# A change to a kernel

A Trainium2 kernel in Tile. Each change is traced through the code before it is run; then its result is given, and at the end why.

## The inputs

From the reference program:

~~~python
D_MODEL = 1024
BATCH = 1
SEQ = 1024
DEPTH = 2
GRID_W = 64
CTX_LEN = 256
EPS = 1e-6
D_FF = 4 * D_MODEL
D_FOURIER = D_MODEL // 2
FOURIER_GROUPS = 4
FOURIER_CH = D_FOURIER // FOURIER_GROUPS
D_SSM = D_MODEL - D_FOURIER
SSM_GROUP = 16
SSM_GROUPS = D_SSM // SSM_GROUP
SSM_STATE = 64
DT_MIN = 0.001
DT_MAX = 0.1
DA_HEAD_DIM = 64
DA_V_DIM = 2 * DA_HEAD_DIM
DA_HEADS = D_MODEL // DA_V_DIM
ROPE_THETA = 10000.0
Q_BLOCK = 128
N_EVEN = (DEPTH + 1) // 2
N_ODD = DEPTH // 2
kernel_name = "hybrid_fourier_s5_diffattn_prefix_dit"
F32 = jnp.float32
_first_inputs = setup_inputs
_narrow_inputs = setup_inputs
~~~

The reference program's inputs, by name, type and shape:

~~~text
x: float32 [1, 1024, 1024]
c: float32 [1, 1024]
ctx: float32 [1, 256, 1024]
c_ctx: float32 [1024]
norm1_g: float32 [2, 1024]
norm2_g: float32 [2, 1024]
ada_w: float32 [2, 1024, 6144]
ada_b: float32 [2, 6144]
mlp_w1: float32 [2, 1024, 4096]
mlp_w2: float32 [2, 4096, 1024]
ev_w_in: float32 [1, 1024, 1024]
ev_w_out: float32 [1, 1024, 1024]
ssm_a_re: float32 [1, 2, 32, 64]
ssm_a_im: float32 [1, 2, 32, 64]
ssm_log_dt: float32 [1, 2, 32]
ssm_b_re: float32 [1, 2, 32, 64, 16]
ssm_b_im: float32 [1, 2, 32, 64, 16]
ssm_c_re: float32 [1, 2, 32, 16, 64]
ssm_c_im: float32 [1, 2, 32, 16, 64]
ssm_d: float32 [1, 512]
ssm_w_glu: float32 [1, 512, 512]
ssm_b_glu: float32 [1, 512]
od_w_in: float32 [1, 1024, 3072]
od_w_out: float32 [1, 1024, 1024]
od_q_norm: float32 [1, 64]
od_k_norm: float32 [1, 64]
od_lambda: float32 [1, 4, 64]
od_head_norm: float32 [1, 128]
~~~

## The kernel

This version passes the check below. Parts that the changes do not touch are left out, as marked.

~~~python
import math
import numpy as np
import concourse.bass as bass
import concourse.tile as tile
from concourse import mybir
from concourse.masks import make_identity
F32 = mybir.dt.float32
F32R = mybir.dt.float32r
I32 = mybir.dt.int32
AF = mybir.ActivationFunctionType
ALU = mybir.AluOpType
AX = mybir.AxisListType
D = 1024
SEQ = 1024
CTX = 256
# ... lines 16 to 27 left out
    for _ in range(3):
# ... lines 29 to 35 left out
ALL = [(0, 512), (512, 512), (1024, 256)]
# ... lines 37 to 40 left out
    def v(self, *shape, p=(0, 128), o=0):
        n = int(np.prod(shape))
        a = self.t[p[0]:p[1], o:o + n]
        if len(shape) > 1:
            names = "abcdefg"[:len(shape)]
            a = a.rearrange("p (%s) -> p %s" % (" ".join(names), " ".join(names)),
                            **{c: s for c, s in zip(names[1:], shape[1:])})
        return a
# ... lines 49 to 54 left out
class Ring:
    def __init__(self, pool, name, bufs, n, dt):
        self.pool, self.name, self.n, self.dt, self.bufs, self.i = pool, name, n, dt, bufs, 0
    def next(self, dt=None):
        self.i += 1
        return Buf(self.pool.tile([128, self.n], dt or self.dt, name=f"{self.name}_{self.i}", tag="t"), self.n)
    def v(self, *shape, **kw):
        return self.next().v(*shape, **kw)
# ... lines 63 to 67 left out
    def v(self, *shape):
        return self.places.pop(0)
# ... lines 70 to 72 left out
    def v(self, *shape):
        r = self.rings[self.i // self.k % len(self.rings)]
        self.i += 1
        return r.v(*shape)
def Turn(buf, n, o=0):
    i = [-1]
    def slot():
        i[0] = (i[0] + 1) % n
        return buf.v(1024, o=o + 1024 * i[0])
    return slot
def weave(*gens):
    gens = list(gens)
    while gens:
        for g in list(gens):
            try:
                next(g)
            except StopIteration:
                gens.remove(g)
        yield
class Stream:
    def __init__(self, k):
        self.k, self.src, self.raw, self.tiles, self.held = k, [], {}, {}, {}
        self.nl = self.ns = self.ng = self.nd = 0
        self.limit, self.eng = None, ("a", "p")
        self.extra, self.depth, self.turn = [], 2, 0
    def add(self, ap, ring="W"):
        self.src.append((ap, ring))
    def load(self):
        if self.nl < min(len(self.src), self.limit or len(self.src)):
            self.turn = (self.turn + 1) % (3 + len(self.extra))
            v = self.k.R.v(1024) if self.turn < 3 else self.extra[self.turn - 3]
            self.k.nc.sync.dma_start(out=v, in_=self.src[self.nl][0])
            self.raw[self.nl] = v
            self.nl += 1
# ... lines 107 to 109 left out
        while self.ns in self.raw and self.room():
# ... lines 111 to 122 left out
        self.held[name] = self.held.get(name, 0) + 1
        self.k.split(self.raw.pop(i), t.v(2, 1024)[:, 0], t.v(2, 1024)[:, 1], self.eng[0], elo or self.eng[1])
        self.tiles[i] = t
        self.ns += 1
        self.load()
    def get(self, *shape):
        i = self.ng
        while self.ns <= i:
            self.split()
        self.ng += 1
        return self.tiles.pop(i).v(2, *shape)
    def done(self, n=1, elo=None):
        for _ in range(n):
            self.held[self.src[self.nd][1]] -= 1
            self.nd += 1
        self.ahead(elo)
class Kern:
    def __init__(self, tc, I, out, dbg=None):
        self.tc, self.nc, self.I, self.out, self.dbg = tc, tc.nc, I, out, dbg or {}
        self.uid = 0
        self.bg, self.small, self.put_off = [], [], False
    def _pool(self, name, bufs, side):
        self.uid += 1
        return self.tc.alloc_tile_pool(name=f"{name}{self.uid}", bufs=bufs,
                                       side={"L": "left", "R": "right"}[side], reuse_waits="tile")
# ... lines 148 to 150 left out
    def ring(self, name, bufs, n, r=False, side="L"):
# ... lines 152 to 179 left out
    def later(self, key, gen):
        self.bg.append((key, gen))
    def step(self, n=1):
        for _ in range(n):
            while self.bg:
                try:
                    next(self.bg[0][1])
                    break
                except StopIteration:
                    self.bg.pop(0)
# ... lines 190 to 194 left out
    def flush(self):
        while self.bg:
            self.step()
    def go(self, gen, n=None):
        while n is None or n > 0:
            try:
                next(gen)
            except StopIteration:
                break
            n = None if n is None else n - 1
# ... lines 205 to 216 left out
    def drip(self, n=1):
        for _ in range(min(n, len(self.small))):
            self.small.pop(0)()
# ... lines 220 to 222 left out
    def tt(self, o, a, b, op):
        self.vec_op(self.nc.vector.tensor_tensor, out=o, in0=a, in1=b, op=op)
# ... lines 225 to 240 left out
        mm(ps, lhsT=lh, rhs=rh, start=first, stop=False)
        mm(ps, lhsT=lh, rhs=rl, start=False, stop=False)
        mm(ps, lhsT=ll, rhs=rh, start=False, stop=last)
# ... lines 244 to 248 left out
        for t0, n in LAT:
# ... lines 250 to 257 left out
        for _ in range(3):
# ... lines 259 to 270 left out
    def norm_scale(self, acc, n, wait, gap):
        nc, m = self.nc, n // 128
        for _ in range(wait):
            yield
        ps = self.pb()
# ... lines 276 to 288 left out
        for _ in range(gap):
# ... lines 290 to 312 left out
    def norm(self, layer, which, t0, n, acc, wait=1, gap=2):
        yield from self.norm_scale(acc, n, wait, gap)
        y, last = self.rs, None
        for d in range(9):
            if d < 8:
                cur = self.norm_apply(layer, which, t0, n, y, d)
                next(cur)
            if d:
                next(last, None)
                self.ready[t0] = d
            last = cur
            yield
    def setup(self):
        nc, I = self.nc, self.I
        self.pp = None
        self.psum_std()
        self.spare, self.ready, self.alt = (5, 6), {}, True
# ... lines 330 to 344 left out
        small = a(40)
# ... lines 346 to 349 left out
        self.W, self.R = self.ring("W", 3, 2048, True), self.ring("R", 3, 1024)
        self.E, self.S = self.ring("E", 5, 512), self.ring("S", 6, 32)
        self.wring = {"W": [self.W, 3]}
        self.ws = Stream(self)
# ... lines 354 to 367 left out
    def mod_col(self, layer, j, cond):
        return self.modc[:, layer, cond, j, :]
    def fin_mod(self, layer, j, conds=(0, 1)):
        if j % 3 == 1:
            w = j // 3
            for c in conds:
                o, g = self.scl[:, layer, w, c, :], self.vec[:, 16 * w + 8 * layer:16 * w + 8 * layer + 8]
                self.nc.gpsimd.tensor_scalar(out=o, in0=self.mod_col(layer, j, c), scalar1=1.0, scalar2=None,
                                             op0=ALU.add)
                self.ptt(o, o, g, ALU.mult)
    def ada_dve(self, layer):
        nc, I = self.nc, self.I
        for chunk in range(24):
            conds = (0, 1) if chunk < 8 else (0,)
            n = len(conds)
            acc = self.Y.v(2, 256)
            for kh in range(2):
                w = self.R.v(4, 256)
                nc.sync.dma_start(out=w, in_=I["ada_w"][layer, 512 * kh:512 * kh + 512,
# ... lines 387 to 389 left out
                for k in range(4):
                    for c in conds:
                        s = self.cs[:, 4 * kh + k, c:c + 1]
                        if kh + k == 0:
                            self.ts(acc[:, c], w[:, k], s, ALU.mult)
                        else:
                            self.stt(acc[:, c], w[:, k], s, acc[:, c], ALU.mult, ALU.add)
# ... lines 397 to 401 left out
            for j in range(2):
                for c in conds:
                    nc.tensor.matmul(ps[:, 2 * j + c:2 * j + c + 1], lhsT=acc[:, c, 128 * j:128 * j + 128],
# ... lines 405 to 407 left out
            for c in conds:
                self.tt(self.modc[:, layer, c, chunk // 4, d0:d0 + 2], ps[:, c:c + 3:2],
                        self.adab[:, layer, 2 * chunk:2 * chunk + 2], ALU.add)
            if chunk % 4 == 3:
                self.fin_mod(layer, chunk // 4, conds)
            yield
    def exp_small(self, o, x, tmp):
        ts, tt, stt = self.ts, self.tt, self.stt
# ... lines 416 to 426 left out
        tt(k, k, z, ALU.subtract)
# ... lines 428 to 430 left out
    def cexp_small(self, o, x_re, x_im, tmp):
        ts, tt, stt = self.ts, self.tt, self.stt
        e, k, r, z, s, c, b, w = tmp[:8]
        n = len(self.small)
        self.exp_small(e, x_re, tmp[8:])
        first, n = self.cut(n), len(self.small)
        ts(k, x_im, 2.0 / math.pi, ALU.mult, 12582912.0, ALU.add)
        ts(k, k, -12582912.0, ALU.add)
        for i, q in enumerate(PIO2):
            stt(r, k, -q, x_im if i == 0 else r, ALU.mult, ALU.add)
        tt(z, r, r, ALU.mult)
        m = len(self.small)
# ... lines 443 to 446 left out
        sine, m = self.cut(m), len(self.small)
# ... lines 448 to 451 left out
        self.small += self.merge(sine, self.cut(m))
# ... lines 453 to 458 left out
        tt(r, c, s, ALU.subtract)
        tt(r, r, w, ALU.mult)
        tt(s, s, r, ALU.add)
        tt(c, c, r, ALU.subtract)
# ... lines 463 to 470 left out
        self.small += self.merge(first, self.cut(n))
        tt(o[0], e, c, ALU.mult)
        tt(o[1], e, s, ALU.mult)
    def ada_load(self, layer, j, k, slot):
        w = slot()
        self.nc.sync.dma_start(out=w, in_=self.I["ada_w"][layer, 128 * k:128 * k + 128, 1024 * j:1024 * j + 1024])
        return w
    def ada_pe(self, layer, j, slot, ahead, w=None, then=None):
        nc, w = self.nc, [] if w is None else w
        while len(w) < ahead:
            w.append(self.ada_load(layer, j, len(w), slot))
        yield
        for k in range(8):
            for c in range(2):
                q = 32 * (2 * (k % 2) + c)
                nc.tensor.matmul(self.PS[7][q:q + 2], lhsT=self.cs[:, k], rhs=w[k][:, 512 * c:512 * c + 512],
                                 start=k < 2, stop=k >= 6)
            if k % 2:
                for _ in range(2):
                    if len(w) < 8:
                        w.append(self.ada_load(layer, j, len(w), slot))
                    elif then:
                        then[1].append(self.ada_load(layer, then[0], len(then[1]), slot))
                yield
        row = self.E.v(512)
        nc.scalar.copy(row[0:98], self.PS[7][0:98])
        yield
        pt = self.PS[7]
        for b in range(4):
            nc.tensor.transpose(pt[:, 128 * b:128 * b + 98], row[0:98, 128 * b:128 * b + 128], self.ident[0:98, 0:98])
        m = self.S.v(2, 2, 2, 4)
        for c in range(2):
            nc.scalar.copy(m[:, :, :, c], pt.rearrange("p (b k h x) -> p k h b x", k=2, h=2, x=32)[..., c])
        yield
        for c in range(2):
            o = self.modc[:, layer, c, j].rearrange("p (h b) -> p h b", h=2)
            self.ptt(o, m[:, 0, :, c], m[:, 1, :, c], ALU.add)
            self.ptt(o, o, self.adab[:, layer, 8 * j:8 * j + 8].rearrange("p (h b) -> p h b", h=2), ALU.add)
        self.fin_mod(layer, j)
    def ssm_params(self, par, e, t):
        nc, tt = self.nc, self.tt
        sm = [e[:, i] for i in range(14)]
        pw = self.pwb.v(9, 2, 32)
        dt, xr, xi = sm[0:3]
        self.exp_small(dt, par[:, 2], sm[3:6])
        tt(xr, par[:, 0], dt, ALU.mult)
        tt(xi, par[:, 1], dt, ALU.mult)
        self.cexp_small((pw[:, 1, 0], pw[:, 1, 1]), xr, xi, sm[3:14])
        nc.gpsimd.memset(pw[:, 0, 0], 1.0)
        nc.gpsimd.memset(pw[:, 0, 1], 0.0)
        f0, f1 = (self.bpb.v(32, o=32 * i) for i in range(2))
        m, t0, q = sm[3:6]
        t1 = pw[:, 1, 1]
        tt(m, par[:, 0], par[:, 0], ALU.mult)
        tt(t0, par[:, 1], par[:, 1], ALU.mult)
        tt(m, m, t0, ALU.add)
        self.vec_op(nc.vector.reciprocal, out=m, in_=m)
        self.ts(t0, pw[:, 1, 0], -1.0, ALU.add)
        tt(f0, t0, par[:, 0], ALU.mult)
        tt(q, t1, par[:, 1], ALU.mult)
        tt(f0, f0, q, ALU.add)
        tt(f0, f0, m, ALU.mult)
        tt(f1, t1, par[:, 0], ALU.mult)
        tt(q, t0, par[:, 1], ALU.mult)
        tt(f1, f1, q, ALU.subtract)
        tt(f1, f1, m, ALU.mult)
# ... lines 537 to 548 stand in the diff
        self.ts(self.CA[:, :, 0, 1], a8[:, 1], -1.0, ALU.mult)
        self.vcopy(self.CA[:, :, 1, 0], a8[:, 1])
    def ssm_bbar(self, B):
        F0, F1 = (self.bpb.v(32, o=32 * i).unsqueeze(2).to_broadcast([128, 32, 16]) for i in range(2))
        bb, tt = self.bbb.v(2, 32, 16), self.tt
        for r in range(2):
            t = self.E.v(32, 16)
            tt(bb[:, r], F0, B[:, r], ALU.mult)
            tt(t, F1, B[:, 1 - r], ALU.mult)
            tt(bb[:, r], bb[:, r], t, ALU.add if r else ALU.subtract)
    def ssm_w(self, c, pool, T):
        tt = self.ptt if pool else self.tt
        Wb = self.Wr.next()
        for d in range(2):
            for g0 in (0, 2):
                col = d * 16 + 4 * c + g0
                def pq(r):
                    if d == 0:
                        return self.pwb.raw(r * 32 + col, [[1, 2], [64, 9], [0, 16]])
                    return self.pwb.raw(8 * 64 + r * 32 + col, [[1, 2], [-64, 9], [0, 16]])
                def cv(r):
                    return self.cb.raw(r * 512 + col * 16, [[16, 2], [0, 9], [1, 16]])
                for i, op in ((0, ALU.subtract), (1, ALU.add)):
                    o = Wb.v(2, 9, 16, o=1168 * i + 592 * d + 144 * g0)
                    tt(o, pq(0), cv(i), ALU.mult)
                    t = T()
# ... lines 575 to 589 stand in the diff
            for ri in range(2):
                nc.scalar.activation(out=self.bpb.raw(256 * ri + 16 * gg, [[128, 2], [32, 4], [1, 16]], p=q),
                                     in_=bb.raw(512 * ri + 64 * c, [[256, 2], [16, 4], [1, 16]], p=q),
                                     func=AF.Copy, scale=1.0 - 2.0 * ri)
        yield
        ps = self.bank(4)
        for d in range(2):
            for ri in range(2):
                for gp in range(4):
                    o = 1168 * ri + 608 * d + 144 * gp
                    nc.tensor.matmul(ps[32 * gp:32 * gp + 32, 128 * d:128 * d + 128], lhsT=BP[:, ri, d, gp],
                                     rhs=Wb.v(128, o=o), start=ri == 0, stop=ri == 1)
        yield
        Kb = self.E.next()
        K = Kb.v(240)
        nc.scalar.copy(K[:, 0:128], ps[:, 128:256])
        nc.scalar.copy(K[:, 128:240], ps[:, 16:128])
        self.tt(K[:, 112:128], K[:, 112:128], ps[:, 0:16], ALU.add)
        self.tt(K[:, 112:128], K[:, 112:128], self.dd[:, c], ALU.add)
        nc.sync.dma_start(out=self.Md[c], in_=Kb.raw(112, [[-16, 8], [1, 128]]))
        yield
    def ssm_v(self, c, d, pool):
        col, tt = d * 16 + 4 * c, self.ptt if pool else self.tt
# ... lines 613 to 616 left out
        def bv(ri):
            return self.bbb.raw(ri * 512 + col * 16, [[16, 4], [1, 16], [0, 8]])
        V, T = self.Vr.v(2, 4, 16, 8), self.E.v(4, 16, 8)
        for r in range(2):
            tt(V[:, r], pv(0), bv(r), ALU.mult)
            tt(T, pv(1), bv(1 - r), ALU.mult)
            tt(V[:, r], V[:, r], T, ALU.add if r else ALU.subtract)
# ... lines 624 to 632 left out
        return VT
    def proj_cm(self, w, t0, n, every=8):
        ps = self.bank(0, 1, 2, 3)[:, :n]
        hh, hl = self.hv(t0, n)
        for k in range(8):
            self.mm3(ps, w[:, 0, k], w[:, 1, k], hh[:, k], hl[:, k], k == 0, k == 7)
            if k % every == every - 1:
                self.step()
        return ps
    def proj_parts(self, w, t0, n, end):
        ps = self.bank(0, 1, 2, 3)[:, :n]
        hh, hl = self.hv(t0, n)
        for k in range(8):
            self.mm3(ps, w[:, 0, k], w[:, 1, k], hh[:, k], hl[:, k], k == 0, k == 7)
            if k == 7:
# ... lines 648 to 663 stand in the diff
        j0 = 33 + t0 // 8 if t0 < SEQ else 0
        nc.scalar.copy(z[:, :, j0:j0 + n // 8], ps.rearrange("p (c s) -> p s c", s=8))
        if t0 == SEQ:
            nc.gpsimd.memset(z[:, :, 32:33], 0.0)
            nc.sync.dma_start(out=self.ud[ct], in_=z)
    def load_u(self, ring, c, half):
        u = ring.v(4, NC)
        self.nc.sync.dma_start(out=u, in_=self.ud[c].rearrange("(g h) s j -> (h s) g j", g=8)[:, 4 * half:4 * half + 4])
        return u
    def states_in(self, c, d, VT, U):
        nc = self.nc
        for gp in range(4):
            ps = self.bank(4, 5, 6)
            o = ps[:, 0:2 * NC].rearrange("p (r j) -> p r j", r=2)
            for ri in range(2):
# ... lines 679 to 685 left out
        at = lambda d, i: d * L + 32 * i
# ... lines 687 to 711 left out
    def f_proj(self, ct, w):
        nc, zp, z = self.nc, self.zp[ct], {}
        P, M = zp.v(640), zp.v(640, o=640)
        for t0, n in ALL:
            ps = self.proj_cm(w, t0, n, 4)
            z[t0] = self.E.v(n)
            nc.scalar.copy(z[t0], ps)
            if t0 == SEQ:
                nc.gpsimd.tensor_copy(self.zc[:, 1, ct:ct + 1], z[t0][:, 0:1])
            elif t0 == 0:
                nc.gpsimd.tensor_copy(self.zc[:, 0, ct:ct + 1], z[t0][:, 0:1])
            if t0 == 512:
                a, b = z[0], z[512]
                for o, op in ((P, ALU.add), (M, ALU.subtract)):
                    self.ptt(o[:, 0:511], a[:, 1:512], b[:, 511:0:-1], op)
                    self.ptt(o[:, 511:512], b[:, 0:1], b[:, 0:1], op)
            if t0 == SEQ:
                a = z[SEQ]
                for o, op in ((P, ALU.add), (M, ALU.subtract)):
                    self.ptt(o[:, 512:640], a[:, 1:129], a[:, 255:127:-1], op)
            yield
    def fourier(self):
        nc, I = self.nc, self.I
        Zc, Z, cm, small = self.Zcb.v(2, 4, 64), self.Zb.v(4, 2, 4, 64), self.cmb.v(128), self.zc
        jobs = [("dft_s", 0, (4,), 129, 1024, 1152), ("dft_l", 0, range(4), 257, 0, 768),
                ("dft_l", 1, range(4), 257, 256, 512)]
        tables = [(I[name][kb, lt] if name == "dft_l" else I[name], n) for name, kb, lts, n, _, _ in jobs
                  for lt in lts]
        loaded = []
        def load(i):
            if i < len(tables):
                loaded.append(self.R.v(2, tables[i][1]))
                nc.sync.dma_start(out=loaded[i], in_=tables[i][0])
        load(0)
        load(1)
        self.load_x()
        for t in (4, 0, 1, 2, 3):
            ps = self.bank(0, 1, 2, 3)
            for g in range(4):
                o = ps[:, 128 * g:128 * g + 128]
                P, M = self.zp[g].v(640), self.zp[g].v(640, o=640)
# ... lines 753 to 758 left out
        ps, quad = self.bank(4, 5, 6), (0, 64, 32, 96)
        for v in range(2):
            for p in range(2):
                for j in range(2):
                    nc.tensor.matmul(ps[64 * j:64 * j + 64, 2 * v + p:2 * v + p + 1], lhsT=cm[:, 0:64],
                                     rhs=small[:, v, 2 * p + j:2 * p + j + 1], start=True, stop=True)
            for g, q in enumerate(quad):
                nc.tensor.matmul(ps[q:q + 1, 4 + v:5 + v], lhsT=small[:, v, g:g + 1], rhs=cm[:, 64:65],
                                 start=True, stop=True)
        zb, zr = self.zb[:, 0:4], self.zb[:, 4:6]
        for v, s in enumerate((SC_LAT, SC_CTX)):
# ... lines 770 to 773 left out
        for job, (name, _, lts, n, t0, m0) in enumerate(jobs):
            P0, Q0, P1, Q1, R = [self.bank(0, 1, 2, 3, 4, 5, 6, 7) for _ in range(5)]
            PQ = ((P0, Q0), (P1, Q1))
            for lt in lts:
# ... lines 778 to 782 left out
                for g, q in enumerate(quad):
                    nc.tensor.matmul(R[q:q + 1, :n], lhsT=z[:, 1, g, 0:1], rhs=w[:, 0], **fl)
                load(i + 2)
                i += 1
            v, m = int(job == 0), n - 1
            r64, e = self.R.v(n), [self.E.v(n) for _ in range(4)]
# ... lines 789 to 792 left out
            nc.scalar.activation(out=r64[0:97], in_=R[0:97, :n], func=AF.Identity, bias=zr[0:97, v:v + 1])
            yield
            pairs = []
            for p in range(2):
                (a, d), s = e[2 * p:2 * p + 2], self.E.v(n)
                tt = self.tt if job == 2 else self.ptt
                tt(s, a, d, ALU.add)
                tt(d, a, d, ALU.subtract)
                pairs.append((d, s))
            for p, (d, s) in enumerate(pairs):
                self.mirror(2 * p, d, s, m, t0, m0, "p")
                yield
            for p, (d, s) in enumerate(pairs):
# ... lines 806 to 814 left out
    def out_f(self):
        for i in range(4):
            w = self.ws.get(2, 4, 128)
            for e in range(2):
                d = 2 * i + e
                for t0, n in ALL:
                    ps = self.bank(0, 1, 2, 3)[:, :n]
                    for k in range(4):
                        self.mm3(ps, w[:, 0, e, k], w[:, 1, e, k], self.yF[:, 0, k, t0:t0 + n],
                                 self.yF[:, 1, k, t0:t0 + n], k == 0, k == 3)
                        if k == 1:
                            self.step()
                    x = self.xv(t0, n)[:, d]
                    self.stt(x, ps, self.mod_col(0, 2, 0 if t0 < SEQ else 1)[:, d:d + 1], x, ALU.mult, ALU.add)
                    self.step()
            self.ws.done(elo="v")
    def out_loads(self, u):
        nc, (c, h) = self.nc, divmod(u, 2)
        U, W, M = self.load_u(self.Ur, c, h), self.Wo.v(2, 512), self.Mo.v(4, 128)
        nc.sync.dma_start(out=W, in_=self.Wd[c].rearrange("p (d x) -> p d x", d=2)[:, :, 512 * h:512 * h + 512])
        nc.sync.dma_start(out=M, in_=self.Md[c].rearrange("(g h) s j -> (h s) g j", g=8)[:, 4 * h:4 * h + 4])
        return U, W.rearrange("p d (g e t) -> p d g e t", g=2, e=2), M
    def ssm_out(self, yS):
# ... lines 838 to 843 left out
        def gather(i):
            b = Ho.next()
# ... lines 846 to 851 left out
        for i in range(16):
            u, gp = divmod(i, 2)
            if gp == 0:
                (U, W, M), G = ld.pop(0), Go.v(4, NC)
            h, ps = H.pop(0), self.bank(4, 5, 6)
            for gg in range(2):
                o = ps[:, NC * gg:NC * gg + NC]
                nc.tensor.matmul(o, lhsT=M[:, 2 * gp + gg], rhs=U[:, 2 * gp + gg], start=True, stop=False)
                for d in range(2):
                    nc.tensor.matmul(o, lhsT=W[:, d, gp, gg], rhs=h[:, gg, d], start=False, stop=d == 1)
            if gp and u < 6:
                ld.append(self.out_loads(u + 2))
            if i < 14:
                H.append(gather(i + 2))
# ... lines 866 to 875 left out
        self.hbufs = [self.buf("hl", 8192, True) for _ in range(2)]
        h0, h1 = self.hbufs
        yS.update({0: h0.v(2, 4, 512), 512: h0.v(2, 4, 512, o=4096), SEQ: h1.v(2, 4, CTX, o=4096)})
        self.yr = self.ring("yt", 2, 8 * NC)
        for c in range(4):
# ... lines 881 to 883 left out
            for t0, n in ALL[2:] + LAT:
                j0 = 33 + t0 // 8 if t0 < SEQ else 0
# ... lines 886 to 888 left out
    def glu(self, yS, yG):
        nc = self.nc
        w = [self.ws.get(2, 4, 128) for _ in range(2)]
        for t0, n in ALL[2:] + LAT:
            for co in range(4):
# ... lines 894 to 897 left out
                s, y = self.E.v(n), self.E.v(n)
# ... lines 899 to 902 left out
                if t0 == SEQ and co == 3:
                    self.ws.ahead()
                self.step()
                if t0 == 512 and co % 2:
                    self.ws.done()
    def out_s(self, yG, hook):
        nc, W, late = self.nc, {}, []
        for t0, n in MIX:
            for i in range(4):
                if i not in W:
                    W[i] = self.ws.get(2, 4, 128)
                w = W[i]
                for e in range(2):
                    d = 2 * i + e
                    ps = self.bank(0, 1, 2, 3)[:, :n]
                    for k in range(4):
                        self.mm3(ps, w[:, 0, e, k], w[:, 1, e, k], yG[t0][:, 0, k], yG[t0][:, 1, k],
                                 k == 0, k == 3)
                        if k == 1:
                            self.step()
                    x, g = self.xv(t0, n)[:, d], self.mod_col(0, 2, 0 if t0 < SEQ else 1)[:, d:d + 1]
                    self.stt(x, ps, g, x, ALU.mult, ALU.add)
                    late.append((t0, n, d))
                    if len(late) > 2:
                        hook(*late.pop(0))
                    if t0 == 512:
                        self.step()
                if t0 == 512:
                    self.ws.done()
        for a in late:
            hook(*a)
    def l0_stream(self):
        I, add = self.I, self.ws.add
        for ct in range(8):
            add(I["ev_in"][ct].rearrange("p a b -> p (a b)"))
# ... lines 938 to 942 left out
        for i in range(4):
            add(I["ev_out"][1, i].rearrange("p a b c -> p (a b c)"), "G" if i else "W")
    def first(self):
        nc, I, b = self.nc, self.I, self.buf
        dt = self.tc.dram_tile
        self.Wd, self.Md = dt([4, 128, 2048], F32, name="w_d"), dt([4, 128, 8, 128], F32, name="m_d")
        self.ud, self.yd = dt([4, 128, 8, NC], F32, name="u_d"), dt([4, 8, 128, NC], F32, name="y_d")
        self.xh = b("xh", 2 * 162 * 32)
        self.xb = {0: self.xh.v(8, 512), 512: self.xh.v(8, 512, o=4096), 1024: self.xh.v(8, CTX, o=8192)}
        self.hbufs = [self.ring("hl", 1, n, True, "R") for n in (8192, 8192, 4096)]
        h0, h1, hc = (r.next(dt) for r, dt in zip(self.hbufs, (F32R, F32, F32)))
        self.hx = {0: self.halves(h0, 512)}
        self.pwb, self.bbb = b("pw", 576, side="R"), b("bb", 1024, side="R")
        V = [self.ring("V", 1, 1024, side="R")]
        self.cb, self.bpb = b("cc", 1024, side="R"), b("bp", 512, side="R")
        self.Wr, self.Wc = self.ring("sw", 2, 2336, side="R"), {}
        vt = V[0].next()
        self.Y, self.Ypair = Fixed([hc.v(512, o=512 * i) for i in range(4)] + [vt.v(256, o=288), vt.v(256, o=544)]), 1
        self.ws.eng = ("a", "v")
        sw = self.Wr.next()
        B, par = sw.v(2, 512), sw.v(3, 32, o=1024)
# ... lines 964 to 970 stand in the diff
        self.drip(28)
        norm = self.norm_full(0, 0, 0, 512)
        self.go(norm, 4)
        self.go(ada[0], 4)
        for _ in range(3):
            self.ws.load()
        nc.sync.dma_start(out=B, in_=I["ssm_bt"])
        nc.sync.dma_start(out=self.cb.v(2, 512), in_=I["ssm_ct"])
        for t0 in (512, SEQ):
            nc.sync.dma_start(out=self.xb[t0], in_=I["xt"][:, :, t0:t0 + 512] if t0 < SEQ else I["ct"])
        self.go(norm, 3)
# ... lines 982 to 1029 stand in the diff
        V.append(self.ring("V", 1, 1024, side="R"))
        self.Vr, self.VTr = Alt(V), self.ring("VT", 2, 1024, side="R")
        zb = b("z", 8 * NC)
        self.zs = [zb.v(8, NC)]
        Ur = self.ring("U", 3, 4 * NC)
        self.ws.eng = ("a", "p")
        self.s_store(3, ps, 0, 512)
        def rest():
            for t0, n in ALL[1:]:
                yield from self.proj_parts(W, t0, n, lambda ps: self.s_store(3, ps, t0, n))
            self.ws.done()
        rest = rest()
        units = [(c, d) for c in range(4) for d in range(2)]
        Vs = [self.ssm_v(*u, False) for u in units[:2]]
        VT, U = [self.ssm_vt(Vs.pop(0))], {}
        for i, (c, d) in enumerate(units):
            if d == 0:
                U = [self.load_u(Ur, c, j) for j in range(2)]
            if i + 2 < 8:
                Vs.append(self.ssm_v(*units[i + 2], i in (0, 3)))
            self.go(rest, 2 if i < 5 else None)
            if i < 7:
                VT.append(self.ssm_vt(Vs.pop(0)))
            self.states_in(c, d, VT.pop(0), U)
        for r in [Ur, zb, self.VTr] + V[::-1] + [self.bbb, self.pwb]:
            r.free()
        T = [b("T", 768) for _ in range(2)]
# ... lines 1057 to 1060 left out
        for cts, js in (((0, 1), (3, 4)), ((2, 3), (5,))):
            A = self.ring("A", 4 if js[0] == 3 else 2, 1024, side="R")
            for j in js:
                self.later("ada", self.ada_pe(0, j, lambda: A.v(1024), A.bufs))
            for ct in cts:
                self.zp.append(b("zp", 1280))
                self.go(self.f_proj(ct, self.ws.get(8, 128)))
                self.ws.limit = self.f_end
                self.ws.done()
            self.flush()
            A.free()
        self.hx_free()
        self.x_alloc("R")
        yFb = b("yF", 2 * 4 * NTOK, True, "R")
        self.yF = yFb.v(2, 4, NTOK)
        self.Zb, self.Zcb = b("Z", 2048, side="R"), b("Zc", 512, side="R")
        f = self.fourier()
        next(f)
        for r in self.zp[::-1] + [self.cmb] + T[::-1]:
            r.free()
        self.go(f, 1)
        self.Zcb.free()
        yS = {}
        self.later("ssm", self.ssm_out(yS))
        self.go(f, 5)
        self.step()
        self.go(f, 5)
        self.Zb.free()
        self.ws.limit = self.stop
        while next(f, 0) is None:
            self.step(3)
# ... lines 1092 to 1094 left out
        self.flush()
        yFb.free()
        self.yr.free()
        h0, h1 = self.hbufs
        hc = b("hc", 4096, True)
        self.hbufs.append(hc)
        self.Y, self.Ypair = self.ring("Y", 3, 512), 2
        G = self.ring("G", 3, 2048, True, "R")
        self.wring["G"] = [G, 3]
        yG = {0: h1.v(2, 4, 512), 512: h1.v(2, 4, 512, o=4096), SEQ: hc.v(2, 4, CTX)}
# ... lines 1105 to 1107 left out
        self.hx = {t: self.halves(h, n) for h, (t, n) in zip(self.hbufs, ALL)}
        self.out_s(yG, self.norm_hook(0, 1, (0, 512, SEQ), wait=(3, 5)))
        self.dump("x1", self.xL.v(8192))
        G.free()
    def halves(self, buf, n):
        return [buf.v(2, 8, n)[:, i] for i in range(2)]
    def hx_views(self, b0, b1, bc=None):
        self.hx = {0: b0, 512: b1}
        if bc is not None:
            self.hx[1024] = bc
    def hv(self, t0, n):
        b = min(t0 // 512, 2) * 512
        return [a[:, :, t0 - b:t0 - b + n] for a in self.hx[b]]
    def mlp_stream(self, layer):
        I, add = self.I, self.ws.add
        up = lambda f: add(I["w1"][layer, f].rearrange("p a b -> p (a b)"))
        down = lambda f: add(I["w2"][layer, f].rearrange("p a b -> p (a b)"))
# ... lines 1125 to 1132 left out
    def mlp(self, layer, blocks, order, H, hook, before=None):
        nf, nt = DFF // 128, sum(n for _, n in blocks)
        hb = [b.v(2, nt) for b in H]
        def up(f, w, bl, steps=()):
            o = hb[f % 3]
            for t0, n in bl:
                ps = self.bank(0, 1)[:, :n]
                hh, hl = self.hv(t0, n)
                for k in range(8):
                    self.mm3(ps, w[:, 0, k], w[:, 1, k], hh[:, k], hl[:, k], k == 0, k == 7)
                    if k in steps and self.bg and self.bg[0][0][0] == "norm":
                        self.step()
                e = self.E.v(n)
# ... lines 1146 to 1148 left out
                self.step()
        def down(f, w, last):
            for t0, n in blocks:
                for d in range(8):
# ... lines 1153 to 1157 left out
                    if last and (t0, n) == blocks[-1] and d == 7:
                        self.ws.done(2, elo="v")
                    x = self.xv(t0, n)[:, d]
                    g = self.mod_col(layer, 5, 0 if t0 < SEQ else 1)[:, d:d + 1]
# ... lines 1162 to 1164 left out
                    if last or d % 2:
                        self.step()
        w = [self.ws.get(8, 128) for _ in range(3)]
        for t0, n in order:
            if before:
                before(t0, n)
            for f in range(3):
                up(f, w[f], [(t0, n)], (0, 2, 4, 5, 6))
                if (t0, n) == order[-1]:
                    self.ws.done()
        for i in range(0, nf, 2):
            down(i, [self.ws.get(8, 128) for _ in range(2)], i + 2 >= nf)
            if i + 2 < nf:
                self.ws.done(2)
            for f in (i + 3, i + 4):
                if f < nf:
                    up(f, self.ws.get(8, 128), blocks)
                    self.ws.done()
    def lam_setup(self):
        nc, I = self.nc, self.I
        l, t = self.E.v(4, 64), self.S.v(5, 2)
# ... lines 1186 to 1190 left out
        self.tt(t[:, 0, 0:1], t[:, 1, 1:2], t[:, 1, 0:1], ALU.subtract)
        self.ts(self.nlam, t[:, 0, 0:1], -LAM_INIT, ALU.add)
    def tables(self, stage):
        nc, I = self.nc, self.I
# ... lines 1195 to 1198 left out
        for i in range(4):
            self.tt(tab[:, i], rp[:, i % 2], g[:, i].unsqueeze(1).to_broadcast([128, 8, 64]), ALU.mult)
            yield
    def proj_stream(self):
        for n, pi in enumerate(PANELS):
            for kp in range(4):
                ring = ("W", "H", "W", "W") if n == 0 else ("W", "W", "W", "X")
                self.ws.add(self.I["od_in"][pi, kp].rearrange("p a b -> p (a b)"), ring[kp])
    def proj_first(self, kind, t, ps, ob):
        nc = self.nc
        s, sq = self.S.v(4, 8), self.E.next()
# ... lines 1210 to 1213 left out
        if t < 8:
            ct = self.tabb.v(4, 8, 64)[:, 2 * kind, t].unsqueeze(1).to_broadcast([128, 8, 64])
# ... lines 1216 to 1248 left out
    def attn_proj(self, begin, rings, last):
        nc = self.nc
        first, split, store = [], [], []
        for n, pi in enumerate(PANELS):
# ... lines 1253 to 1255 left out
            W = [None] * 4
            for t in range(nt):
                if n == 0 and t % 4 == 0:
                    self.flush_norm(128 * t)
                tr, fs, ready = iter(()), iter(()), None
                if store:
                    tr = store.pop(0)
                if split:
                    ready = split.pop(0)
# ... lines 1265 to 1308 left out
    def core_q(self, h, half):
# ... lines 1310 to 1318 left out
        self.heads[h]["Q"].append(Q)
    def attn_core(self, oS, P, tail):
# ... lines 1321 to 1325 left out
        def begin(h, qt):
            if qt == 0:
                O = self.R.v(8, 128) if h + 1 < NH else self.Kr.v(8, 128).bitcast(F32)
# ... lines 1329 to 1345 left out
        def combine(it):
# ... lines 1347 to 1350 left out
            self.ptt(P[1][:, :POOL], P[1][:, :POOL], c.to_broadcast([128, POOL]), ALU.mult)
# ... lines 1352 to 1369 left out
        def store(h, qt):
            it = items.pop((h, qt))
            self.ts(heads[h]["O"][:, qt], self.PV[:, 0:128], it["st"][:, 0, 3:4], ALU.mult)
        def power(h, qt):
            O, t2 = heads[h]["O"], heads[h]["t"]
            nc.scalar.activation(out=self.E.v(128), in_=O[:, qt], func=AF.Square,
                                 accum_out=t2[:, 0, qt:qt + 1])
        todo = []
        def drip(k):
            for _ in range(min(k, len(todo))):
                todo.pop(0)()
        def norm(h, half):
            O, t2 = heads[h]["O"][:, 4 * half:4 * half + 4], heads[h]["t"][:, :, 4 * half:4 * half + 4]
            ms, y, u = t2[:, 0], t2[:, 1], t2[:, 2]
            todo.append(lambda: self.ts(ms, ms, 1.0 / 128, ALU.mult, EPS, ALU.add))
            todo.extend(self.rstd_steps(ms, y, u))
            todo.append(lambda: self.ptt(O, O, y.unsqueeze(2).to_broadcast([128, 4, 128]), ALU.mult))
            outs.append((h, half))
        def out(h, half):
# ... lines 1389 to 1391 left out
            e = self.E.v(512)
            nc.scalar.activation(out=e, in_=self.TB, func=AF.Copy, scale=self.gs)
            hi, lo = oS[:, 0, h, 512 * half:512 * half + 512], oS[:, 1, h, 512 * half:512 * half + 512]
            todo.append(lambda: nc.vector.tensor_copy(hi, e))
            todo.append(lambda: self.ptt(lo, e, hi.bitcast(F32), ALU.subtract))
            todo.append(lambda: self.made.add((h, half)))
        seq = [(h, qt) for h in range(NH) for qt in range(8)]
        n, outs, ready = len(seq), [], []
        self.made = set()
        at = lambda i: seq[i] if 0 <= i < n else None
        for i in range(n + 5):
            cur, last, turned, old, done = (at(i - j) for j in range(5))
            if last:
                combine(items[last])
            if done:
                store(*done)
# ... lines 1408 to 1425 left out
            if done:
                power(*done)
            drip(2)
# ... lines 1429 to 1437 left out
            drip(2 if cur else 99)
            if old:
                pv(old[0], items[old], (8, 9, 4, 5, 6))
            if ready:
                out(*ready.pop(0))
            if outs and not todo:
                ready.append(outs.pop(0))
# ... lines 1445 to 1450 left out
            if done and done[1] % 4 == 3:
                norm(done[0], done[1] // 4)
            tail(i - n)
        while todo or outs or ready:
            drip(99)
            tail(5)
            if ready + outs:
                out(*(ready or outs).pop(0))
    def out_attn(self, oS, hook):
        for t0, n in LAT:
            for ds in ((0, 1, 2), (3, 4, 5), (6, 7)):
                w, ps = {}, {}
                def mm(d, ks):
                    for k in ks:
                        self.mm3(ps[d], w[d][:, 0, k], w[d][:, 1, k], oS[:, 0, k, t0:t0 + n],
                                 oS[:, 1, k, t0:t0 + n], k == 0, k == 7)
                        if k == 3:
                            self.step()
                def end(d):
# ... lines 1470 to 1472 left out
                    self.step()
                early = t0 + ds[0] == 0
                for d in ds:
                    w[d], ps[d] = self.ws.get(8, 128), self.bank(*range(6))
# ... lines 1477 to 1479 left out
                    else:
                        end(d)
                        self.ws.done()
                if early:
                    for d in ds:
                        mm(d, (7,))
                        end(d)
                    self.ws.done(3)
                yield
    def norm_hook(self, layer, which, at_once=(0,), pool=False, wait=(2, 2)):
        acc = {}
        def hook(t0, n, d):
            if t0 in at_once:
                if d == 0:
                    acc[t0] = [self.Y.v(n) for _ in range(2 if pool else 1)]
                self.sumsq(acc[t0], self.xv(t0, n)[:, d], d, n)
                if d == 7:
                    self.later(("norm", t0), self.norm(layer, which, t0, n, acc[t0], *wait))
# ... lines 1498 to 1511 stand in the diff
        self.proj_stream()
        self.stop = len(self.ws.src)
        for t in range(2):
            for d in range(8):
                self.ws.add(self.I["od_out"][d].rearrange("p a b -> p (a b)"), "K" if t == 0 and d == 3 else "W")
        self.mlp_stream(1)
    def hx_free(self):
        for b in self.hbufs[::-1]:
            b.free()
    def run(self, upto=99):
        with self.tc.manual_schedule():
            self.setup()
            self.weights()
            self.first()
            self.second()
        for r in (self.S, self.E, self.R, self.W, self.xL):
# ... lines 1528 to 1531 left out
    def second(self):
# ... lines 1533 to 1535 left out
        self.later("ada", self.ada_dve(1))
        self.later("lam", iter((self.lam_setup(),)))
        hook = self.norm_hook(1, 0, pool=True)
        self.mlp(0, ALL, MIX, [H0, H1, H2], hook, before=lambda t0, n: self.flush_norm(t0))
# ... lines 1540 to 1544 left out
        self.qd = dt([16, 2, 128, SEQ], F32R, name="q_d")
        self.kd = dt([16, 128, NTOK], F32R, name="kk_d")
        self.vd = dt([8, 128, 10, 128], F32, name="v_d")
        xd = dt([128, 3, SEQ], F32, name="x_d")
        xs = self.xL.v(8, SEQ)[:, 5:8]
        self.tabb = b("tab", 2304, side="R")
        rings = [self.ring("hs", 2, 1024, True, "R")]
        self.heads = {}
        self.later("tab", self.tables(rings[0].v(1024)))
        def begin(n):
            if n == 1:
                self.flush()
# ... lines 1557 to 1562 left out
                rings.append(self.ring("T", 2, 1024, side="R"))
            if n == 5:
                self.ws.extra, self.ws.depth = [], 2
        def last(t):
            if t == 4:
# ... lines 1568 to 1573 left out
                self.Kr = self.ring("K", 2, 2560, True, "R")
# ... lines 1575 to 1583 left out
        P = [self.ring("P", 3, 1280), self.ring("R", 2, 1280), self.ring("wT", 2, 1280), self.ring("s2", 3, 32)]
        hook = self.norm_hook(1, 1, (0, 512))
        gen, self.early = self.out_attn(oS, hook), []
        def tail(i):
            if i in (-3, 0):
                self.ws.limit, self.ws.eng = None if i == 0 else self.ws.ns + 2, ("a", "v")
                if i == 0:
                    self.wring["K"] = [self.Kr.next(), 1]
# ... lines 1592 to 1594 left out
            if i in (-1, 0, 1) or (7, 0) in self.made and len(self.early) < 5:
                self.early.append(next(gen))
# ... lines 1597 to 1604 left out
        for _ in gen:
            pass
        self.ws.eng = ("a", "p")
        self.psum_std()
        H = [b(f"H{i}", 2 * SEQ, True) for i in range(3)]
        self.dump("x3", self.xL.v(8192))
        def put(t0, n, d):
            nc.sync.dma_start(out=self.out[:, d, t0:t0 + n], in_=self.xL.v(8, SEQ)[:, d, t0:t0 + n])
        self.mlp(1, LAT, LAT, H, put, before=lambda t0, n: self.flush_norm(t0))
        for h in H[::-1] + [hb0, self.Y, oSb]:
            h.free()
def _constants():
# ... lines 1617 to 1628 left out
    a = dft(SEQ).reshape(2, 4, 128, 513)
    big = np.stack([a[..., 0:257], a[..., 256:513]]).transpose(0, 2, 3, 1, 4)
    small = dft(CTX).transpose(1, 0, 2)
    half = 32
    inv = np.float32(10000.0) ** (-np.arange(0, half, 2, dtype=np.float32) / np.float32(half))
    tok = np.arange(SEQ)
    C, S = np.zeros((SEQ, 64)), np.zeros((SEQ, 64))
    for ax, pos in enumerate((tok // 64, tok % 64)):
# ... lines 1637 to 1642 left out
    return dict(dft_c=f(cm), dft_l=f(big), dft_s=f(small), rope=f(rope.reshape(128, 1024)))
def _layout(x, c, ctx, c_ctx, norm1_g, norm2_g, ada_w, ada_b, mlp_w1, mlp_w2, ev_w_in, ev_w_out,
            ssm_a_re, ssm_a_im, ssm_log_dt, ssm_b_re, ssm_b_im, ssm_c_re, ssm_c_im, ssm_d, ssm_w_glu,
            ssm_b_glu, od_w_in, od_w_out, od_q_norm, od_k_norm, od_lambda, od_head_norm):
    A = np.asarray
    x, ctx = A(x)[0], A(ctx)[0]
    r = {}
    r["xt"] = x.reshape(SEQ, 8, 128).transpose(2, 1, 0)
    r["ct"] = ctx.reshape(CTX, 8, 128).transpose(2, 1, 0)
# ... lines 1652 to 1677 left out
    ct = lambda a: A(a)[0].reshape(32, 2, 16, 64).transpose(1, 3, 0, 2).reshape(128, 512)
    r["ssm_ct"] = np.stack([ct(ssm_c_re), ct(ssm_c_im)], 1)
# ... lines 1680 to 1688 left out
    sw = lambda a: a.reshape(2, 2, 16)[:, ::-1].reshape(64)
    gq, gk = A(od_q_norm)[0], A(od_k_norm)[0]
    r["qk_g"] = np.broadcast_to(np.concatenate([gq, sw(gq), gk, sw(gk)]), (128, 256))
# ... lines 1692 to 1699 left out
    arrays, I = {}, {}
    for name, a in _layout(**inputs).items():
        arrays[f"in_{name}_dram"] = a
        I[name] = nc.dram_tensor(f"in_{name}_dram", a.shape, F32, kind="ExternalInput").ap()
# ... lines 1704 to 1709 left out
~~~

## The check

Each version is built for the chip and then run in the instruction-level simulator with its race detector on. The run must end, and the outputs must be finite and agree with the reference within bounds. A version can fail by a data race, a semaphore race, a deadlock, NaN or inf, wrong values, a read of memory that it has not written, or a refusal by the build. The simulator fills memory that was never written with NaN and refuses most reads of bytes that still belong to an earlier tile. Tile gives a tile its slot at its first write; tiles of one tag take their slots in the order in which the code first writes them, while other ready work may be reordered; a deadlock over slots is found when the kernel is built.

## Change 1, to the kernel above

~~~diff
--- before.py
+++ after.py
@@ -537,12 +537,13 @@
         for n in (1, 2, 4):
             a, b = pw[:, 1:n + 1], pw[:, n]
             o = pw[:, n + 1:2 * n + 1]
-            w = t[:, 0:n]
+            w = [t[:, r, 0:n] for r in range(2)]
+            B = [b[:, i].unsqueeze(1).to_broadcast([128, n, 32]) for i in range(2)]
             for r in range(2):
-                B = [b[:, i].unsqueeze(1).to_broadcast([128, n, 32]) for i in range(2)]
                 tt(o[:, :, r], a[:, :, 0], B[r], ALU.mult)
-                tt(w, a[:, :, 1], B[1 - r], ALU.mult)
-                tt(o[:, :, r], o[:, :, r], w, ALU.add if r else ALU.subtract)
+                tt(w[r], a[:, :, 1], B[1 - r], ALU.mult)
+            for r in range(2):
+                tt(o[:, :, r], o[:, :, r], w[r], ALU.add if r else ALU.subtract)
         a8 = pw[:, 8].rearrange("p r (d g) -> p r d g", d=2)
         for k in range(2):
             self.vcopy(self.CA[:, :, k, k], a8[:, 0])
@@ -575,15 +576,14 @@
                     tt(t, pq(1), cv(1 - i), ALU.mult)
                     tt(o, o, t, op)
                     yield
+        self.Wc[c] = Wb
+    def ssm_k(self, c):
+        nc, Wb, bb = self.nc, self.Wc.pop(c), self.bbb
         for ri in range(2):
             for gg in range(2):
                 src = Wb.raw(ri * 1168 + 16, [[144, 8], [1, 128]], p=(64 * gg, 64 * gg + 64))
                 dst = self.Wd[c, 64 * ri:64 * ri + 64].rearrange("p (g e t) -> p g e t", g=8, e=2)[:, :, gg]
                 self.nc.sync.dma_start(out=dst, in_=src)
-        self.Wc[c] = Wb
-        yield
-    def ssm_k(self, c):
-        nc, Wb, bb = self.nc, self.Wc.pop(c), self.bbb
         BP = self.bpb.v(2, 2, 4, 32)
         for gg in range(2):
             q = (64 * gg, 64 * gg + 64)
@@ -648,16 +648,13 @@
                 end(ps)
             if k % 2:
                 yield
-    def s_proj(self, w, t0, n, other):
+    def s_proj(self, w, t0, n, beside):
         ps, (hh, hl) = [self.bank(0, 1, 2, 3)[:, :n] for _ in w], self.hv(t0, n)
         for k in range(8):
-            while self.ready.get(t0, 0) <= k:
-                self.step()
+            assert self.ready.get(t0, 0) > k
             for p, a in zip(ps, w):
                 self.mm3(p, a[:, 0, k], a[:, 1, k], hh[:, k], hl[:, k], k == 0, k == 7)
-            self.step(3 if t0 < SEQ else 1)
-            if (t0, k) in other:
-                self.go(other[t0, k], 1)
+            beside(k)
         return ps
     def s_store(self, ct, ps, t0, n):
         nc, z = self.nc, self.zs[ct % len(self.zs)]
@@ -964,7 +961,7 @@
         nc.sync.dma_start(out=par, in_=I["ssm_a"])
         nc.sync.dma_start(out=self.xb[0], in_=I["xt"][:, :, 0:512])
         turn, w0, self.alt, self.put_off = Turn(h1, 8), [], False, True
-        self.ssm_params(par, sw.v(14, 32, o=1120), sw.v(4, 32, o=1568))
+        self.ssm_params(par, sw.v(14, 32, o=1120), sw.v(2, 4, 32, o=1568))
         self.put_off = False
         ada = [self.ada_pe(0, 1, turn, 8, then=(0, w0)), self.ada_pe(0, 0, turn, 8, w=w0)]
         next(ada[0])
@@ -982,48 +979,76 @@
         self.go(ada[0])
         self.go(ada[1], 2)
         self.go(norm, 3)
-        self.drip(999)
+        self.drip(16)
         self.go(ada[1])
-        W = [self.ws.get(8, 128) for _ in range(3)]
+        self.ws.limit = 3
+        W = [self.ws.get(8, 128) for _ in range(2)]
         self.go(norm, 1)
-        j2 = self.ada_pe(0, 2, Turn(hc, 2, 2048), 2)
+        W.append(self.ws.get(8, 128))
+        self.go(norm, 1)
+        def slots():
+            while True:
+                yield hc.v(1024, o=2048)
+                yield hc.v(1024, o=3072)
+                for _ in range(3):
+                    yield self.R.v(1024)
+        slot = slots()
+        j2 = self.ada_pe(0, 2, lambda: next(slot), 5)
         next(j2)
-        def late(t0, n, r):
-            self.hx[t0] = self.halves(r.next(), n)
-            return self.norm_full(0, 0, t0, n, 5)
-        def norms(norm):
-            args = [(t0, n, r) for (t0, n), r in zip(ALL[1:], self.hbufs[1:])]
-            n512 = late(*args[0])
-            yield from weave(norm, n512)
-            yield from n512
-            self.go(j2)
-            yield from late(*args[1])
         def prep():
-            def slow(g):
-                for _ in g:
-                    yield
-                    yield
-            w = [self.ssm_w(c, c < 3, (lambda: vt.v(2, 9, 16)) if c < 3 else lambda: self.E.v(2, 9, 16)) for c in range(4)]
-            yield from slow(w[0])
-            self.ssm_bbar(B.rearrange("p a (b c) -> p a b c", b=32))
-            nc.gpsimd.memset(self.bpb.v(512), 0.0)
-            for c in (1, 2, 3):
-                yield from slow(w[c])
-                yield from self.ssm_k(c - 1)
-            yield from self.ssm_k(3)
-        self.later("norm", weave(norms(norm), prep()))
+            w = [self.ssm_w(c, True, lambda: vt.v(2, 9, 16)) for c in range(3)]
+            while self.small:
+                self.drip(6)
+                yield
+            yield from w[0]
+            yield from w[1]
+            yield from self.ssm_k(0)
+            yield from w[2]
+            yield from self.ssm_k(1)
+            yield from self.ssm_k(2)
+        prep = prep()
+        w3 = self.ssm_w(3, False, lambda: self.E.v(2, 9, 16))
         self.zs = [self.xh.v(8, NC, o=8 * NC * i) for i in range(3)]
-        other = {k: j2 for k in ((0, 5), (0, 7), (512, 0), (512, 2))}
-        for t0, n in ALL:
-            while t0 not in self.hx:
-                self.step()
-            for ct, ps in enumerate(self.s_proj(W, t0, n, other)):
+        def block(t0, n, beside):
+            for ct, ps in enumerate(self.s_proj(W, t0, n, beside)):
                 self.s_store(ct, ps, t0, n)
-                if t0 == SEQ:
-                    self.ws.done()
+        def beside(k):
+            self.go(norm, 1)
+            self.go(prep, 1)
+        block(0, 512, beside)
+        self.go(norm)
+        norm = self.norm_full(0, 0, 512, 512, 0, 0)
+        self.go(norm, 4)
+        self.go(j2, 1)
+        self.go(prep, 3)
+        self.go(j2, 1)
+        self.go(prep, 3)
+        self.hx[512] = self.halves(self.hbufs[1].next(), 512)
+        self.go(norm, 4)
+        self.ssm_bbar(B.rearrange("p a (b c) -> p a b c", b=32))
+        nc.gpsimd.memset(self.bpb.v(512), 0.0)
+        block(512, 512, beside)
+        self.go(norm)
+        norm = self.norm_full(0, 0, SEQ, CTX, 0, 0)
+        self.go(norm, 4)
+        self.go(j2, 1)
+        self.go(prep, 2)
+        self.go(j2)
+        self.ws.limit = None
+        for _ in range(3):
+            self.ws.load()
+        self.go(prep, 2)
+        self.hx[SEQ] = self.halves(self.hbufs[2].next(), CTX)
+        self.go(norm, 4)
+        block(SEQ, CTX, lambda k: (beside(k), self.go(w3, 1)))
+        self.go(norm)
+        for _ in W:
+            self.ws.done()
+        self.go(prep)
+        self.go(w3)
+        self.go(self.ssm_k(3))
         W = self.ws.get(8, 128)
         ps = self.proj_cm(W, 0, 512, 2)
-        self.flush()
         self.alt = True
         for r in (self.Wr, self.bpb, self.cb):
             r.free()
@@ -1498,14 +1523,14 @@
             elif d == 7:
                 self.later(("norm", t0), self.norm_full(layer, which, t0, n))
         return hook
-    def norm_full(self, layer, which, t0, n, wait=1):
+    def norm_full(self, layer, which, t0, n, wait=1, gap=2):
         acc = [self.Y.v(n) for _ in range(self.Ypair)]
         for d in range(8):
             self.sumsq(acc, self.xv(t0, n)[:, d], d, n)
             self.drip(3)
             if d % 2:
                 yield
-        yield from self.norm(layer, which, t0, n, acc, wait)
+        yield from self.norm(layer, which, t0, n, acc, wait, gap)
     def weights(self):
         self.l0_stream()
         self.mlp_stream(0)
~~~

### Trace

**Step 1. Hunks in order.**
- Power loop in `ssm_params`: the temporary becomes two halves `t[:, r, 0:n]`, and products are issued before the combines.
- `ssm_w` and `ssm_k`: the four `Wd` DMAs move to the head of `ssm_k`, and `ssm_w` loses its last yield.
- `s_proj`: the polling loop becomes `assert self.ready.get(t0, 0) > k`, and stepping goes to `beside(k)`.
- `ssm_params` call: `sw.v(2, 4, 32, o=1568)`.
- `first`: an explicit schedule of `norm`, `j2`, `prep` and `w3`. It touches ring "sw" (2 bufs), R (3 bufs), `hc`, `hbufs[1]`, `hbufs[2]` and the limit of `ws`.
- `norm_full`: a `gap` argument.

**Step 2. Power loop.** For n=4, `a = pw[:, 1:5]`, `o = pw[:, 5:9]` and `w[r]` is [128, 4, 32]. The real part is a0·b0 − w0 with w0 = a1·b1. The imaginary part is a0·b1 + w1 with w1 = a1·b0. Source and destination powers are disjoint. In `sw`, B ends at 1024, `par` at 1120, the 14 temporaries at 1568 and `t` at 1824, below 2336. The arithmetic and the space hold.

**Step 3. Does the assert on `ready` hold?** The first norm gets 4+3+3+1+1 = 12 calls: four in the sums, one wait, two gap yields, then d=0..4, so `ready` is 4 if the left-out lines of `norm_scale` hold no yield. `beside(k)` adds one per k. For 512, with wait and gap 0, four calls after the sums give `ready` = 3, and one more per k. Each leads k. `hx[512]` and `hx[SEQ]` are set before the second `self.go(norm, 4)`. Extra yields in the left-out lines cannot be excluded, but up to two would be harmless.

**Step 4. `j2` slots.** The five loads ahead take hc 2048, hc 3072 and three R tiles. After k=1, w[5] and w[6] take the hc places of w[0] and w[1], already used. After k=3, w[7] takes the R slot of w[2], already used. `self.ws.limit = 3` keeps the stream out of R meanwhile. `self.go(j2)` ends before `self.hbufs[2].next()`, so hc has no later reader there. The norm of 512, with its accumulator in hc, is also finished by then. The three `ws.load()` calls come after `self.go(j2)`. This part closes.

**Step 5. Who owns the "sw" slots?** `self.Wr = self.ring("sw", 2, 2336, side="R")`. Tile 1 is `sw` (B, par, temporaries). Each `ssm_w(c)` calls `Wb = self.Wr.next()` at its first `next`. `Wb` is last read in `ssm_k(c)`: by the `Wd` DMAs at its head and by `rhs=Wb.v(128, o=o)` in its second step. A third tile needs `sw` released, a fourth needs the second released, and so on.

**Step 6. Count the yields of `prep`.** `ssm_w` yields inside d (2), g0 (2) and i (2), so 8 times, and its last yield is gone. `ssm_k` yields 3 times. Let s be the number of drip yields. Then w[0] takes calls s+1..s+8, w[1] s+9..s+16, ssm_k(0) s+17..s+19, w[2] s+20..s+27, ssm_k(1) s+28..s+30.

**Step 7. Calls given to `prep`.** Block 0 gives 8, then 3+3 make 14, and `ssm_bbar` follows. Block 512 gives 8 (22), then 2+2 make 26. In block SEQ, k=0 runs `beside(0)` as call 27, then `self.go(w3, 1)`, which draws the tile for c=3.

**Step 8. Is the slot for c=3 free then?** The matmuls of ssm_k(1) are emitted at call s+29. Call 27 is earlier for every s, zero included. So w3 starts before Wb1 has been read. The size of `small` decides which form it takes, since parts of `exp_small` and `cexp_small` are left out.

**Step 9. Case s = 8 or more.** At call 27 w[2] has not begun (it begins at 28). So w3 takes the fourth tile, if anything in the slot of Wb0. At call 28, in beside(1), w[2] draws the fifth tile, which needs Wb1's slot. Its first write is `self.ptt` on the Pool queue and must wait for the readers of Wb1, the DMAs and matmuls of ssm_k(1). Those are emitted only in `self.go(prep)` after the block. In between, `s_store` at SEQ emits `nc.gpsimd.memset(z[:, :, 32:33], 0.0)`, behind the blocked Pool write (`self.tc.manual_schedule()` keeps each engine's instructions in the order written). Then comes `nc.sync.dma_start(out=self.ud[ct], in_=z)`, which waits for that memset. The `Wd` DMAs of ssm_k(1) stand behind it on the same sync sequencer, where a semaphore wait is held before dispatch. The cycle is Pool write, release of Wb1, Wd DMA, ud DMA, Pool memset, Pool write. A larger s only moves w[2] later; while it starts inside the block the cycle is the same.

**Step 10. Case s from 1 to 7.** Now w[2] has begun by call 27, holding Wb0's slot, and w3 needs Wb1's. Its writes are on Vector (`pool` is False), emitted at k=0..7. They wait for ssm_k(1), whose matmuls come at call 30 at the earliest. Vector work of the norm for the next k would stand behind them, with PE's `mm3` waiting on that norm, ahead of ssm_k(1)'s matmuls in PE order. The engine split of `norm_apply` is left out, so this link is not fully shown. The slot request in emission order still precedes its release.

**Step 11. The early end of the same count.** With s at most 5, w[1] starts by call 14, before `ssm_bbar` reads B in `sw`, and it needs exactly the slot of `sw`. So a short `small` list only brings another early slot request. After call 14 with s above 5, `ssm_bbar` precedes w[1] and this one is harmless.

**Step 12. Rest.** `ssm_bbar` reads f0 and f1 before `gpsimd.memset(self.bpb.v(512), 0.0)`, in order. ssm_k(0) begins at call s+17, after `ssm_bbar`. `vt` temporaries take 0..287 and the SEQ accumulators start at 288. `ws.done()` comes after all reads of W. No earlier fault appears.

**Step 13. Weighing.** Values, banks and R slots hold up. The decisive matter is the two-slot ring "sw": w3 asks for a tile while Wb1 is unread for any length of `small`. For the likely lengths the cycle over Pool and sync closes in printed lines. Such a slot deadlock would be reported while the kernel is built. The forecast is a deadlock.

Verdict before the run: it deadlocks (chance of passing: 10 in 100).

### Result

The version deadlocked.

~~~text
DeadlockException: Deadlock detected!
Tile sw25_5_901 (needed by I-902, InstTensorTensor from kernel.py::209) is waiting for a slot of tag 't' of pool 'sw25' (bufs=2); all of that tag's slots are held by sw25_3_664, sw25_4_856.
If the tiles on a line above must be live at the same time, raise bufs= for their tag or give some of them another tag.
  line 1730, in kernel: with _tile.TileContext(nc) as tc:
~~~

## Trying a fix

Steps 8 and 10 found this: sw25_3_664 is Wb1 and sw25_5_901 is the fourth `ssm_w` tile, likely w3's if line 209 is Vector's helper. Its first write must follow ssm_k(1). Ordering w3 after `prep` needs no third buffer, hence no more SBUF.

~~~diff
--- before.py
+++ after.py
@@ -1041,5 +1041,5 @@
         self.hx[SEQ] = self.halves(self.hbufs[2].next(), CTX)
         self.go(norm, 4)
-        block(SEQ, CTX, lambda k: (beside(k), self.go(w3, 1)))
+        block(SEQ, CTX, beside)
         self.go(norm)
         for _ in W:
~~~

The last block now advances only the norm and `prep`. Both `self.go(prep)` and the existing `self.go(w3)` follow it, so w[2] always draws tile 4 after ssm_k(0), and w3 draws tile 5 after ssm_k(1) and ssm_k(2), before ssm_k(3). Values and space are unchanged. The remaining risk is a fault hidden behind the first: the norm's yields against the assert, or the reuse of `hc` and R slots. A pass is likely. Chance of passing: 82 in 100.

The patched version passed the check.

The run confirms that starting w3 after `prep` removes the deadlock; the patched version was not run on a chip. Which buffer the fifth tile belonged to is not settled: reading line 209 as Vector's helper is a guess at left-out lines, marked "likely". The patch cures the fault. It gives up w3 beside the last block. Drawing w3 inside `prep`, between `ssm_k(1)` and `ssm_k(2)`, would also keep the slot order, but that version was not run.

## Why change 1 failed

With two slots, a further tile is first written only once one of the two tiles that hold them is released, so the last reads of that tile must not wait for this write. Emitting them before it keeps data and queue order from making them wait for it. The rule comes from the refusal by the build and from the emission order in the code.

Before the change, `for c in (1, 2, 3):` ran `yield from slow(w[c])` and then `yield from self.ssm_k(c - 1)`. The buffer of c=3 was therefore drawn only after `ssm_k(1)` had been emitted.

On a chip. The build stops while the instructions are being ordered, so no program exists and nothing reaches a chip.

The trace in hindsight. Steps 5 to 8 decided it, and their counts recompute correctly.

Step 9 is false in "A larger s only moves w[2] later": for s from 10 to 18, `ssm_k(0)` emits its matmuls at call s+18, at least 28. The fourth tile would then be requested at call 27, before Wb0 is read out. The message instead shows the fourth tile placed.

Step 11's early request, needing s at most 5, also stands in the patched version, which passed, so it is absent or harmless; s is likely at most 9. Which of c=2 and c=3 was the fifth tile stays open, and with it the choice between steps 9 and 10.

Steps 3, 10 and 12 (its accumulator placement) rest partly on left-out lines.

To carry over. When generators that draw from one small ring are interleaved by hand, number every draw and every last read in emission order. Check that the last reads that free a slot for tile i + bufs are emitted before its first write, or, where they come later, that nothing makes them wait for that write.
